# A change to a kernel

A Trainium2 kernel in raw Bass. Each change is traced through the code before it is run; then its result is given, and at the end why.

## The inputs

From the reference program:

~~~python
D_MODEL = 1024
BATCH = 1
SEQ = 512
DEPTH = 1
PLE_DIM = 256
NSA_HEADS = 8
NSA_KV_GROUPS = 2
NSA_REP = NSA_HEADS // NSA_KV_GROUPS
NSA_HEAD_DIM = 64
NSA_WIDTH = NSA_HEADS * NSA_HEAD_DIM
CMP_BLOCK = 32
CMP_STRIDE = 16
SEL_BLOCK = 64
N_SEL = 16
WINDOW = 512
SEL_Q_CHUNK = 16
MLA_HEADS = 8
Q_LORA = 256
KV_LORA = 128
QK_NOPE = 64
QK_ROPE = 32
V_DIM = 64
MLA_WIDTH = MLA_HEADS * V_DIM
ROPE_THETA = 10000.0
MAX_POS_OFFSET = 4096
D_FF = 2816
CONV_WIDTH = 3
Q_BLOCK = 128
EPS = 1e-6
NEG = -1e30
BIG = 1e9
IN_SIZES = (NSA_WIDTH, 6 * NSA_KV_GROUPS * NSA_HEAD_DIM, 3 * NSA_HEADS, Q_LORA, KV_LORA, QK_ROPE, 2 * D_MODEL)
N_IN = NSA_WIDTH + 6 * NSA_KV_GROUPS * NSA_HEAD_DIM + 3 * NSA_HEADS + Q_LORA + KV_LORA + QK_ROPE + 2 * D_MODEL
D_MIX = D_MODEL
HEAD_DIM = 64
D_HYENA = D_MIX // 2
D_FOURIER = D_MIX - D_HYENA
N_HYENA_HEADS = D_HYENA // HEAD_DIM
N_FOURIER_GROUPS = D_FOURIER // HEAD_DIM
N_MIX_HEADS = N_HYENA_HEADS + N_FOURIER_GROUPS
SHORT_CONV = 3
def setup_inputs(seed=0):
    out = dict(first_inputs(seed))
    for name, value in second_inputs(seed + 1).items():
        if name != "x":
            out[name + "_2"] = value
    return out
def setup_inputs(seed=0):
    import zlib
    import numpy as np
    out = dict(_drawn_inputs(seed))
    spreads = {}
    factors = {'nsa_pos_k': 5.247,
     'nsa_ck_b1': 8.0,
     'nsa_cv_b1': 3.381,
     'b_conv': 2.717,
     'norm1_g_2': 3.368,
     'conv_b_2': 3.219,
     'f_b_in_2': 4.641,
     'f_b_mid_2': 3.717,
     'f_freq_2': 5.31,
     'mix_g_2': 4.229,
     'norm2_g_2': 4.277,
     'b_group_2': 4.987,
     'b_router_2': 7.997,
     'final_g_2': 2.947}
    for name, (base, spread) in spreads.items():
        noise = np.random.default_rng([zlib.crc32(name.encode()), seed]).standard_normal(out[name].shape)
        drawn = base * np.exp(spread * noise) if base else spread * noise
        out[name] = jnp.asarray(drawn.astype(out[name].dtype))
    for name, factor in factors.items():
        out[name] = (out[name] * factor).astype(out[name].dtype)
    return out
~~~

## The kernel

This version passes the check below. Parts that the changes do not touch are left out, as marked.

~~~python
from contextlib import ExitStack
import numpy as np
import concourse.bass as bass
from concourse import mybir
F32 = mybir.dt.float32
F32R = mybir.dt.float32r
BF16 = mybir.dt.bfloat16
I32 = mybir.dt.int32
ALU = mybir.AluOpType
ACT = mybir.ActivationFunctionType
AX = mybir.AxisListType
P = 128
T = 512
NT = T // P
# ... lines 15 to 34 left out
HALVES = [slice(0, CHUNK // 2), slice(CHUNK // 2, CHUNK)]
HALVED = 3
LAST_QUARTERS = [slice(CHUNK // 2, 3 * CHUNK // 4), slice(3 * CHUNK // 4, CHUNK)]
# ... lines 38 to 78 left out
PLACE_FREE = {"up": [("w_used", W_O)], "ple": [("w_used", W_DOWN)], "pgate": [("w_used", W_DOWN), ("up_g", NF)], "in2": [("w_used", W_PLE), ("rows_low", 8 + NF)]}
# ... lines 80 to 90 left out
COLS = [("g_pre_mix", 8), ("g_pre_ffn", 8), ("norm1", 8), ("norm2", 8), ("mix_g", 8), ("g_q", 2), ("g_kv", 1),
        ("w_conv", 3 * 2 * NF), ("b_conv", 2 * NF), ("conv_w", 3 * 12), ("conv_b", 12), ("b1k", 1), ("b1v", 1),
        ("w2k", 64), ("w2v", 64), ("pos_k", 32), ("pos_v", 32), ("f_b_in", 1), ("f_freq", 3), ("f_b_mid", 2),
        ("f_w_in", 64), ("f_w_mid", 128), ("r_bias", 36)]
# ... lines 95 to 106 left out
    _at += _w
N_CST = _at
SLOPES = [2.0 ** (-(h + 1)) for h in range(HEADS)]
# ... lines 110 to 116 stand in the diff
xg_in idx_in lg_done
spare_in at_in at_out gathers moe_x fin_y""".split()
NORMS = ["n1", "n2", "n3", "n4", "n5"]
# ... lines 120 to 131 left out
def build(nc, W, EX, x, cols, csts, cmp_tab, pos, grows, pT, fconst, fwout, decay, frow, out):
    ctx = ExitStack()
    with ctx:
# ... lines 135 to 142 left out
        S = {n: sem(n) for n in SEMS}
# ... lines 144 to 149 left out
        pb = ctx.enter_context(nc.psum_tensor("banks", [P, 8, 512], F32))
# ... lines 151 to 161 left out
        X = sb("resid", [P, NT, D])
# ... lines 163 to 167 left out
        arena_r, arena = two_views("arena", [P, ARENA])
        fifth_r, fifth_home = two_views("fifth_home", [P, 3584])
# ... lines 170 to 173 left out
        def col(name, a=0, w=1):
            o = COL[name][0] + a
            return colt[:, o:o + w]
        def cs(name):
            return cst[:, CST[name][0]:CST[name][1]]
        def ar(off, n):
            return arena[:, off:off + n]
# ... lines 181 to 236 left out
        side_high, side_low = [fifth_r[:, at:at + 2 * T].rearrange("p (k t) -> p k t", k=2) for at in (1024, 2560)]
# ... lines 238 to 240 left out
        def plain(ap):
            return ap.bitcast(F32)
# ... lines 243 to 256 left out
        def parts(name, m):
# ... lines 258 to 260 left out
            elif (name, m) == ("merge", 0):
                place = fifth_r[:, 0:2048]
# ... lines 263 to 269 left out
        def high_act(act, name, m):
# ... lines 271 to 291 left out
            nc.scalar.activation(parts(name, m)[:, 0, :], tile(tile_n), ACT.Copy).then_inc(S["w_high"], 1)
# ... lines 293 to 296 left out
        def low_pool(pool, name, first=0, end=None):
            for m in range(first, SPLIT[name][1] if end is None else end):
                tile_n = SPLIT[name][0] + m
                w = parts(name, m)
                pool.wait_ge(S["w_high"], MADE.index(tile_n) + 1)
                nc.gpsimd.tensor_tensor(w[:, 1, :], tile(tile_n), plain(w[:, 0, :]), ALU.subtract).then_inc(S["w_low"], 1)
# ... lines 303 to 309 left out
        def rows_act(act, k):
            act.wait_ge(S["mg_ev"], ND)
            rows_free(act, "w_o", k)
            nc.scalar.activation(split_rows("w_o", k)[:, 0, :], mT[:, k, :], ACT.Copy).then_inc(S["h_high"], 1)
        def split_dve(dve, chain, name, src, first=0, end=None):
            for k in range(first, SPLIT[name][1] if end is None else end):
                high, low = [split_rows(name, k)[:, v, :] for v in range(2)]
# ... lines 317 to 321 left out
                nc.vector.tensor_tensor(low, src[:, k, :], plain(high), ALU.subtract).then_inc(S["rows_low"], 1)
        def split_features(pe, name, m, bank, high, low, turn, first=0):
            w = parts(name, m)
            n = MADE.index(SPLIT[name][0] + m) + 1
            if m != first:
                pe.wait_ge(S["w_high"], n)
                for k in range(ND):
                    for part, b in enumerate((high, low)):
# ... lines 330 to 337 left out
            for k in range(ND):
                pe.wait_ge(S["hT_low"], ND * turn + k + 1)
                for part, b in enumerate((high, low)):
# ... lines 341 to 356 left out
        def split_tokens(pe, name, done, pairs, ready, high=None, low=None, order=None, tail=2):
            base, K, _ = SPLIT[name]
            def one(k, i, terms=((0, 0), (0, 1), (1, 0))):
# ... lines 360 to 363 left out
                else:
                    f = order[k] if order else k
                    u = [high[:, f, i * P:(i + 1) * P], low[:, f, i * P:(i + 1) * P]]
# ... lines 367 to 431 left out
        def tile(n):
            return ring[:, slot(n), :]
# ... lines 434 to 455 left out
        vCS = ar(20480, 4096).rearrange("p (f w c) -> p f w c", f=4, w=2)
        Kn = ar(26624, 512)
        KA = [turns_pm[:, 0, 0, :], sums_pm[:, 0, 1, :], turns_pm[:, 0, 2, :], sums_pm[:, 0, 0, :]]
# ... lines 459 to 467 stand in the diff
        y_high, y_low = [ar_r(off, D) for off in (24576, 25600)]
        sil = ar(26624, 512)
        router = st[:, 16:16 + 36 * ND]
# ... lines 471 to 497 left out
        RT = ar(22528, 1536)
# ... lines 499 to 508 left out
        def row_bank(half, k):
            return 6 if half else 2 + k // 2
# ... lines 511 to 536 left out
            before, count, first, tiles = BANKS[stage]
            return (S["w_used"], tiles) if j == count - 1 else (S["tf_mm"], 1)
        def by_halves(b):
            return isinstance(b, int) and b >= N_PAIR - HALVED
# ... lines 541 to 553 stand in the diff
            low_pool(pool, "in2", 11, 12)
            pool.wait_ge(S["pool_chain"], 2)
            TT(absb[0], absb[0], absb[2], ALU.add).then_inc(S["pool_chain"], 1)
            low_pool(pool, "in2", 12)
# ... lines 558 to 561 left out
            TT(zt[:, :, :], zt[:, :, :], by_channel(fbias), ALU.mult).then_inc(S["pool_chain"], 1)
            low_pool(pool, "out2", 0, 2)
            tr_wait(pool, "x0")
            pool.wait_ge(S["hn_y"], NT)
# ... lines 566 to 572 stand in the diff
                TT(YA[:, g, :], prod[n % 2][:, 0, :], prod[n % 2][:, 1, :], ALU.subtract)
                TT(YB[:, g, :], prod[n % 2][:, 2, :], prod[n % 2][:, 3, :], ALU.add).then_inc(S["y_ready"], 1)
            pool.wait_ge(S["pool_chain"], 6)
            low_pool(pool, "out2", 2, 4)
            pool.wait_ge(S["hn_y"], 2 * NT)
            low_pool(pool, "out2", 4)
            for i in range(NT):
                pool.wait_ge(S["row_ready"], i + 1)
                pool.dma_start(rows[i * P:(i + 1) * P, :], row_place[i]).then_inc(S["rows_st"] if i < 2 else S["side_in"], 16)
# ... lines 582 to 586 left out
            pool.wait_ge(S["side_in"], 80)
            pool.wait_ge(S["idx_in"], 1)
            def gather(at):
                pool.indirect_dma_start(out=Xg, out_offset=None, in_=rows,
                                        in_offset=bass.IndirectOffsetOnAxis(ap=at, axis=0),
# ... lines 592 to 621 left out
        def expert_stream(sp):
# ... lines 623 to 631 left out
            sp.wait_ge(S["flt_mm"], 3 + NT + 1)
# ... lines 633 to 658 left out
            sp.wait_ge(S["side_in"], 80)
            spare_in(1, (0, 1))
            for base, whole, last in ((0, "ex_gate", 1), (2, "ex_up", 1), (4, "ex_down", 2)):
                for q in range(4):
                    part = slice(1024 * q, 1024 * q + 1024)
# ... lines 664 to 708 left out
            for half in range(2):
                at = slice(512 * half, 512 * half + 512)
                sp.wait_ge(S["fin_y"], NT + half)
                sp.dma_start(out[T - P:T, at], X[:, NT - 1, at]).then_inc(S["out_st"], 16)
            sp.wait_ge(S["out_st"], 16 * (NT + 1))
        def second_pe(pe):
            used = S["w_used"]
            pe.wait_ge(S["pg_sig"], 1)
            keep_turning(pe, 12, 0)
            pe.wait_ge(S["pg_sig"], NT)
            tr_pe(pe, "n3", xn, NT, ND, ready=S["norm_xn"], before=2 * NT, between=(18, 22))
            def in2_step(n):
                if 4 <= n < 8:
                    pe.wait_ge(S["in2_f"], n - 3)
                elif n >= 8:
                    pe.wait_ge(S["in2_conv"], n - 7)
# ... lines 725 to 733 left out
            def two_halves(bank, basis, u):
                for e in range(2):
                    r = slice(e * ROWS, (e + 1) * ROWS)
                    last = nc.tensor.matmul(pb[r, bank, :], basis[:, r], u[e], start=True, stop=True)
                return last
# ... lines 739 to 756 stand in the diff
            in2_step(1)
            in2_step(2)
            filter_layer(1)
# ... lines 760 to 765 left out
            filter_out(1)
            in2_step(7)
            filter_out(2)
            filter_out(3)
# ... lines 770 to 783 stand in the diff
            pe.wait_ge(S["in2_conv"], 12)
            for m in range(4):
                if m == 2:
                    tr_wait(pe, "z")
# ... lines 788 to 897 left out
            def logits_back(p):
                pe.wait_ge(S["n4_ev_dve"], NT + p + 1)
                pe.wait_ge(S["n4_ev_act"], NT + p + 1)
                for e in range(2):
                    at = slice(64 * e, 64 * e + 36)
# ... lines 903 to 970 left out
            def slot_weights():
                for j in range(2 * NT):
                    pe.wait_ge(S["slot_ready"], 4 + 3 * NT + j)
                    last = nc.tensor.matmul(pb[:, 5, 0:P], plain(slot_row_r[:, j, :]), slot_value[:, j, :], start=(j == 0), stop=(j == 2 * NT - 1))
# ... lines 975 to 1004 left out
            def product(b, c, bank, done):
                both_in(b, c)
                for k in range(ND):
# ... lines 1008 to 1021 left out
                    for e in range(2):
                        r = slice(e * ROWS, (e + 1) * ROWS)
# ... lines 1024 to 1035 left out
            def down(b):
# ... lines 1037 to 1042 left out
                for h in range(2):
                    if h and by_halves(b):
                        second_halves_in(b, 4)
                    for k in range(4):
                        if isinstance(b, int) and b == N_PAIR - 1 and h and k == 2:
                            last_quarters_in()
                        for e in range(2):
                            r = slice(e * ROWS, (e + 1) * ROWS)
# ... lines 1051 to 1118 left out
        def second_act(act):
            tr_act(act, "n3", hT_r, ND, "norm1")
            for n in range(16):
# ... lines 1122 to 1125 left out
                if m < 12:
                    nc.scalar.activation(uc[:, m, :], pb[:, n % 4, :], ACT.Identity, scale=col("conv_w", 12 + m),
                                         bias=col("conv_b", m)).then_inc(S["in2_lin"], 1)
                else:
# ... lines 1130 to 1139 stand in the diff
                        nc.scalar.activation(absb[i][:, 512:1024], HB[:, i, :], ACT.Abs).then_inc(S["flt_act"], 1)
            tr_act(act, "z", zt, NT, bank0=4)
            for m in range(4):
                for q in range(2):
                    formed(act, "channel", 2 * m + q)
                    nc.scalar.activation(vCS[:, q::2, :, m * P:(m + 1) * P],
                                         pb[:, 2 * m + q, :].rearrange("p (f w c) -> p f w c", f=2, w=2), ACT.Copy)\
                        .then_inc(S["tf_act"], 1)
            for f in range(4):
                formed(act, "time", f)
                nc.scalar.activation(YF[:, f, :], pb[:, f, :], ACT.Copy)
                nc.scalar.activation(ysq_f[:, f, :], pb[:, f, :], ACT.Square).then_inc(S["hn_sq_f"], 1)
            high_act(act, "out2", 0)
            def filter_copies(first, end):
                spectrum = (KA[0], Kn, KB[0], KA[1], KB[1], KA[2], KB[2], KA[3], KB[3])
                for j in range(first, end):
                    formed(act, "filter", max(j, 1))
                    nc.scalar.activation(spectrum[j], pb[:, 5 + j % 3, :], ACT.Copy).then_inc(S["tf_act"], 1)
            def head_roots(turn, half):
                act.wait_ge(S["hn_ms"], turn)
                nc.scalar.activation(hnr[:, half], hns[:, half], ACT.Sqrt, scale=1.0 / 64, bias=cs("eps")).then_inc(S["hn_rt"], 1)
            filter_copies(0, 3)
            tr_act(act, "x0", x0t, NT)
            head_roots(1, slice(32, 64))
# ... lines 1164 to 1166 left out
            def y2_copy(b):
                act.wait_ge(S["turned"], TURNS["y2"][0] + (b + 4) % 8 + 1)
                nc.scalar.activation(y2_dst(y2_high(b), b), y2_src(b), ACT.Copy, scale=col("mix_g", b)).then_inc(S["copied_act"], 1)
            for b in (4, 5, 6, 7):
                y2_copy(b)
            for j in range(4):
                formed(act, "inverse", 2 * j + 1)
                nc.scalar.activation(V[:, j, :], pb[:, (2 * j + 5) % 8, :], ACT.Copy).then_inc(S["tf_act"], 1)
# ... lines 1175 to 1179 left out
            head_roots(2, slice(0, 16))
            head_roots(3, slice(16, 32))
# ... lines 1182 to 1192 left out
            def x_turned(i):
                act.wait_ge(S["n4_tr"], 2 * i + 2)
                nc.scalar.activation(xT[i][:, 4:8, :], pb[:, 2 * i + 1, :].rearrange("p (k c) -> p k c", k=4), ACT.Copy)\
                    .then_inc(S["n4_ev_act"], 1)
            def logits_out(p):
                act.wait_ge(S["n4_tr"], 2 * NT + p + 1)
                nc.scalar.activation(LT[0:36, p, :], pb[0:36, 4 * p, 0:P], ACT.Copy).then_inc(S["n4_ev_act"], 1)
            def scale_row(i):
                act.wait_ge(S["norm_xn"], 3 * NT + i + 1)
                nc.scalar.activation(row_place[i], X[:, i, :], ACT.Copy, scale=rms_columns("n4", i)[2]).then_inc(S["row_ready"], 1)
# ... lines 1203 to 1222 left out
            for k in range(4):
# ... lines 1224 to 1227 left out
                last = nc.scalar.activation(XT[:, k, :], pb[:, row_bank(0, k), k * P:(k + 1) * P], ACT.Copy, scale=gain2[:, k:k + 1])
                last.then_inc(S["rt_exp"] if k < 3 else S["x_ev_act"], 1)
            act.wait_ge(S["slot_ready"], NT + 3)
            nc.scalar.activation(slot_row_r[:, :, :], row16, ACT.Copy).then_inc(S["rt_exp"], 1)
            def rows_act(b):
                act.wait_ge(S["x_tr"], b * 2 + 2)
                for k in range(4):
                    last = nc.scalar.activation(XT[:, 4 + k, :], pb[:, 7, k * P:(k + 1) * P], ACT.Copy,
# ... lines 1236 to 1240 left out
            def hidden_act(b):
                act.wait_ge(S["h_tr"], b + 1)
                nc.scalar.activation(hbT[:, :, :], pb[:, 2, :].rearrange("p (k c) -> p k c", k=4), ACT.Copy).then_inc(S["h_ev"], 1)
            def result_act(b, p):
                if isinstance(b, int) and b == 0:
                    act.wait_ge(S["p_ready"], 1)
                for h in range(2):
                    act.wait_ge(S["ex_down"], b * 2 + h + 1)
                    nc.scalar.activation(y_high[:, h * 512:(h + 1) * 512], pb[:, 3 + h, :], ACT.Copy, scale=p).then_inc(S["y_hi"], 1)
# ... lines 1250 to 1285 left out
        def second_dve(dve, chain):
            def L(ins):
                link(dve, chain, ins)
            TT, TS, STT = nc.vector.tensor_tensor, nc.vector.tensor_scalar, nc.vector.scalar_tensor_tensor
            tr_split_dve(dve, "n3", hT_r, in2_low, S["hT_low"], gain="norm1")
# ... lines 1291 to 1299 stand in the diff
                bank = 4 + 2 * (i % 2)
                TT(HF[:, i, :], pb[:, bank, :], decs[:, i, :], ALU.mult)
                ins = TT(HB[:, i, :], pb[:, bank + 1, :], decs[:, i, :], ALU.mult)
                if i == 0:
                    L(ins)
                    ins = nc.vector.memset(HB[0:1, 0, :], 0.0)
                ins.then_inc(S["flt_dve"], 1)
            def convolve(n):
                m = IN2_ORDER[n]
                dve.wait_ge(S["in2_lin"], n - 3)
                u = pb[:, n % 4, :]
                L(STT(out=uc[:, m, 1:T], in0=u[:, 0:T - 1], scalar=col("conv_w", m), in1=uc[:, m, 1:T],
                      op0=ALU.mult, op1=ALU.add))
                STT(out=uc[:, m, 0:T - 1], in0=u[:, 1:T], scalar=col("conv_w", 24 + m), in1=uc[:, m, 0:T - 1],
                    op0=ALU.mult, op1=ALU.add).then_inc(S["in2_conv"], 1)
                if m >= 8:
                    dve.wait_ge(S["in2_conv"], n - 3)
                    TT(uc[:, m - 4, :], uc[:, m - 4, :], uc[:, m, :], ALU.mult).then_inc(S["z_ready"], 1)
            def eighths(sums, turns, first, third):
# ... lines 1319 to 1321 left out
                L(STT(out=sums[2], in0=turns[1], scalar=HALF_ROOT, in1=third, op0=ALU.mult, op1=ALU.subtract))
                L(TT(turns[1], turns[0], turns[1], ALU.add))
                STT(out=turns[0], in0=turns[0], scalar=2.0, in1=turns[1], op0=ALU.mult, op1=ALU.subtract)\
# ... lines 1325 to 1327 left out
            dve.wait_ge(S["in2_f"], 4)
            by_part = uF.rearrange("p m (k c) -> p k m c", k=4)
            TT(f_even[:, 0:2, :, :], by_part[:, 0:2, :, :], by_part[:, 2:4, :, :], ALU.add)
            L(TT(f_even[:, 2:4, :, :], by_part[:, 0:2, :, :], by_part[:, 2:4, :, :], ALU.subtract))
            TT(f_sum[:, 0, :, :], f_even[:, 0, :, :], f_even[:, 1, :, :], ALU.add)
            TT(f_sum[:, 1, :, :], f_even[:, 0, :, :], f_even[:, 1, :, :], ALU.subtract).then_inc(S["mixed"], 1)
# ... lines 1334 to 1351 stand in the diff
            convolve(11)
            dve.wait_ge(S["flt_mm"], 3 + NT + 1)
            L(nc.vector.reciprocal(rsum_b, pb[:, 4, :]))
            TS(rsum_b, rsum_b, 2.0 / (2 * T), None, ALU.mult).then_inc(S["flt_dve"], 1)
# ... lines 1356 to 1361 left out
            L(TT(turns_z[:, 2:4, :], zt[:, 0:2, :], zt[:, 2:4, :], ALU.subtract))
# ... lines 1363 to 1365 left out
            def head_sums(half, squares):
                nc.vector.tensor_reduce(hns[:, half], squares.rearrange("p i (h c) -> p (i h) c", c=64), AX.X, ALU.add)\
                    .then_inc(S["hn_ms"], 1)
            def head_inverses(turn, half):
                dve.wait_ge(S["hn_rt"], turn)
                L(nc.vector.reciprocal(hni[:, half], hnr[:, half]))
# ... lines 1372 to 1375 left out
            head_sums(slice(32, 64), ysq_f)
            tr_dve(dve, "x0", x0t, NT)
            head_inverses(1, slice(32, 64))
            for i in range(NT):
                heads(YF, i, 32 + 8 * i)
            def y2_lows(b, copied, count):
                dve.wait_ge(copied, copies_before("y2")[copied is S["copied_dve"]] + count)
                STT(out=y2_dst(out2_low[:, b, :], b), in0=y2_src(b), scalar=col("mix_g", b), in1=y2_dst(plain(y2_high(b)), b),
                    op0=ALU.mult, op1=ALU.subtract).then_inc(S["hT_low"], 1)
            def y2_split(b, count):
                dve.wait_ge(S["turned"], TURNS["y2"][0] + (b + 4) % 8 + 1)
                TS(y2_dst(y2_high(b), b), y2_src(b), col("mix_g", b), None, ALU.mult).then_inc(S["copied_dve"], 1)
# ... lines 1388 to 1401 left out
            for q in range(2):
                dve.wait_ge(S["tf_act"], 17 + q + 1)
                TT(even[:, q, :], pb[:, 4 + 2 * q, :], V[:, q, :], ALU.add)
                TT(even[:, 2 + q, :], pb[:, 4 + 2 * q, :], V[:, q, :], ALU.subtract).then_inc(S["combined"], 1)
# ... lines 1406 to 1411 left out
            TT(odd[:, 1, :], pb[:, 0, :], V[:, 2, :], ALU.subtract)
# ... lines 1413 to 1416 left out
            L(TT(odd[:, 3, :], pb[:, 2, :], V[:, 3, :], ALU.subtract))
# ... lines 1418 to 1421 left out
            L(TT(odd[:, 3, :], odd[:, 2, :], odd[:, 1, :], ALU.subtract))
# ... lines 1423 to 1427 left out
            head_sums(slice(0, 16), ysq_h[:, 0:2, :])
            dve.wait_ge(S["hn_sq_h"], 4)
            head_sums(slice(16, 32), ysq_h[:, 2:4, :])
            head_inverses(2, slice(0, 16))
            heads(YH, 0, 0)
            heads(YH, 2, 8)
            head_inverses(3, slice(16, 32))
# ... lines 1435 to 1453 left out
            L(nc.vector.tensor_copy(gain2, col("norm2", 0, ND)))
            w36 = router.rearrange("p (k c) -> p k c", c=36)
            dve.wait_ge(S["cols_in"], 32)
            TT(w36, w36, col("norm2", 0, ND).unsqueeze(2).broadcast_to([P, ND, 36]), ALU.mult).then_inc(S["rt_lg"], 1)
# ... lines 1458 to 1472 left out
            def scaled_logits(p):
                dve.wait_ge(S["lg_done"], p + 1)
                for i in (2 * p, 2 * p + 1):
                    last = STT(out=lg[:, i, :], in0=pb[:, 2 * i, 0:36], scalar=rstd[:, i:i + 1], in1=col("r_bias", 0, 36),
# ... lines 1477 to 1488 left out
            def first_of(src, n, iota, best, mark, low):
# ... lines 1490 to 1492 left out
                L(nc.vector.tensor_reduce(low, mark, AX.X, ALU.min))
            gbest, low, gmark = RT[:, 312:316], RT[:, 316:320], by_t(336, 4)
            first_of(glog, 4, cs("giota"), gbest, gmark, low)
            L(TT(gmark, gmark, low.unsqueeze(2).broadcast_to(b4), ALU.subtract))
# ... lines 1497 to 1503 left out
            def choose(c, best):
                low = number[:, 4 * c:4 * c + 4]
                first_of(masked, 32, cs("eiota"), best, mark, low)
                TT(sel[:, c, :, :], mark, low.unsqueeze(2).broadcast_to([P, NT, 32]), ALU.is_equal).then_inc(S["sel_ready"], 1)
# ... lines 1508 to 1522 left out
            TT(two, best2, best1, ALU.subtract).then_inc(S["rt_g"], 1)
            TT(differences, glog, gbest.unsqueeze(2).broadcast_to(b4), ALU.subtract).then_inc(S["rt_g"], 1)
# ... lines 1525 to 1568 left out
            def rest_of_y(b, p):
                for h in range(2):
                    dve.wait_ge(S["y_hi"], b * 2 + h + 1)
                    STT(out=y_low[:, h * 512:(h + 1) * 512], in0=pb[:, 3 + h, :], scalar=p, in1=plain(y_high[:, h * 512:(h + 1) * 512]),
                        op0=ALU.mult, op1=ALU.subtract).then_inc(S["y_lo"], 1)
            def add_pair(b, tiles, banks=PLACE):
                for i in tiles:
# ... lines 1576 to 1579 left out
                    half = X[:, i, :].rearrange("p (b c) -> p b c", b=2)
                    TT(half, half, pb[:, first:second + 1:second - first, :], ALU.add).then_inc(S["added"], 1)
# ... lines 1582 to 1586 left out
            TS(idx[:, 0:FIRST], pb[:, 5, 0:FIRST], float(T), None, ALU.add).then_inc(S["idx_in"], 1)
# ... lines 1588 to 1728 left out
        def _(pool):
# ... lines 1730 to 1742 left out
            pool.dma_start(fifth_home[:, 2560:3584], pT).then_inc(S["side_in"], 16)
# ... lines 1744 to 1747 left out
            nc.gpsimd.tensor_tensor(q_first, q_first, crossed[0], ALU.subtract).then_inc(S["q_rope"], 1)
# ... lines 1749 to 1753 left out
            for u in range(N_UNIT):
# ... lines 1755 to 1763 left out
                if u in (24, 25):
                    half = slice(512 * (u - 24), 512 * (u - 24) + 512)
# ... lines 1766 to 1858 left out
        def tr_pe(pe, n, src, A, B, bank0=0, ready=None, before=0, between=()):
# ... lines 1860 to 1865 left out
            for a, b in order:
                if n == "n2" and a == 0 and b == 4:
                    pe.wait_ge(S["ple_ev"], 1)
# ... lines 1869 to 1885 left out
        def tr_split_dve(dve, n, high, low, done, B=ND, gain=None, bank0=0):
            for b in range(B):
                turned, g = pb[:, bank0 + b, :], col(gain, b) if gain else 1.0
                dve.wait_ge(S["copied_act"], copies_before(n)[0] + b + 1)
                nc.vector.scalar_tensor_tensor(out=low[:, b, :], in0=turned, scalar=g, in1=plain(high[:, b, :]),
                                               op0=ALU.mult, op1=ALU.subtract).then_inc(done, 1)
# ... lines 1892 to 1904 left out
        def _(pe):
# ... lines 1906 to 2095 left out
            pe.wait_ge(S["side_in"], 16)
# ... lines 2097 to 2099 left out
            for h in range(2):
# ... lines 2101 to 2103 left out
                last.then_inc(*((used, 2) if h else (S["ple_mm"], 1)))
# ... lines 2105 to 2111 left out
            split_tokens(pe, "down", S["post_mm"], ((2, 3), (0, 1)), lambda q: pe.wait_ge(S["up_g"], NF - 1 + q))
            pe.wait_ge(S["w_low"], MADE.index(W_PLE + 1) + 1)
            for i in range(1, NT):
# ... lines 2115 to 2121 left out
                last.then_inc(*((S["ple_mm"], 1) if i < NT - 1 else (used, 2)))
            pe.wait_ge(S["post_x"], 2 * NT)
            for b in range(ND):
                pe.wait_ge(S["ple_ev"], b // 2 + 1)
# ... lines 2126 to 2128 left out
            split_tokens(pe, "pgate", S["pg_mm"], ((0, 1), (2, 3)), lambda q: pe.wait_ge(S["hT_low"], 3 * ND + 4 * q + 4),
# ... lines 2130 to 2132 left out
        def _(act):
# ... lines 2134 to 2155 left out
            for i in range(NT):
                act.wait_ge(S["w_used"], W_PROJ_V)
                nc.scalar.activation(cqkv[:, i, :], pb[:, i, 0:416], ACT.Copy).then_inc(S["proj_mla_ev"], 1)
            high_at(act, W_CMP - 1)
            act.wait_ge(S["mla_stat"], 1)
            nc.scalar.activation(ropet[:, 0:128], ropet[:, 128:256], ACT.Sin).then_inc(S["mla_func"], 1)
# ... lines 2162 to 2164 left out
            nc.scalar.activation(gates[:, :, :], pb[:, 4:8, 256:280], ACT.Copy).then_inc(S["proj_v_ev"], 1)
            nc.scalar.activation(Vsw[:, :, :], pb[:, 4:8, 0:256], ACT.Copy).then_inc(S["proj_v_ev"], 1)
            for b in range(3):
                act.wait_ge(S["mla_tr"], b + 1)
                nc.scalar.activation(cqT[:, b, :], pb[:, b, :], ACT.Copy,
                                     scale=col("g_q", b) if b < 2 else col("g_kv")).then_inc(S["mla_tr_ev"], 1)
# ... lines 2171 to 2173 left out
            nc.scalar.activation(gk[:, 0:31], pb[:, 4, 0:31], ACT.Gelu_apprx_tanh, bias=col("b1k")).then_inc(S["cmp_gelu"], 1)
# ... lines 2175 to 2181 left out
            nc.scalar.activation(kTm[DH:QK, 4, :], pb[DH:QK, 7, :], ACT.Copy).then_inc(S["mla_act"], 1)
            for j, bank in enumerate((2, 3, 4, 0)):
                act.wait_ge(S["mla_up"], 2 + j)
                nc.scalar.activation(qTm[:, j, :], pb[:, bank, :], ACT.Copy, scale=QK_SCALE).then_inc(S["mla_act"], 1)
            def v_up(i):
                act.wait_ge(S["mla_up"], 6 + i)
                nc.scalar.activation(Vm[:, i, :], pb[:, (7, 1, 2, 3)[i], :], ACT.Copy).then_inc(S["mla_act"], 1)
# ... lines 2189 to 2192 left out
            for j, bank in enumerate((6, 5)):
                act.wait_ge(S["mla_up"], 10 + j)
                nc.scalar.activation(kTm[:, j, :], pb[:, bank, :], ACT.Copy).then_inc(S["mla_act"], 1)
            for g in range(2):
                act.wait_ge(S["cs_pe"], g + 2)
                nc.scalar.activation(PcT[:, g, :], pb[:, 2 + g, :], ACT.Copy).then_inc(S["cs_act"], 1)
# ... lines 2199 to 2207 left out
            def copy_turned(u):
# ... lines 2209 to 2214 left out
                nc.scalar.activation(PTs[:, u % 2, 1, 0:nk], pb[:, 5, 0:nk], ACT.Copy).then_inc(S["at_ev_act"], 1)
            for u in range(N_UNIT):
# ... lines 2217 to 2219 left out
                if u == 0:
                    for pr in range(2):
                        act.wait_ge(S["cs_pe"], pr + 4)
                        nc.scalar.activation(O_nsa[:, pr, :], pb[:, 4 + pr, :], ACT.Copy).then_inc(S["cs_act"], 1)
                if u == 22:
                    high_act(act, "merge", 0)
                if u in (45, 46):
                    act.wait_ge(S["at_o"], 6)
                    for k in range(2 * (u - 45), 2 * (u - 45) + 2):
                        nc.scalar.activation(nsa_high[:, k, :], O_nsa[:, k, :], ACT.Copy).then_inc(S["nsa_hi"], 1)
# ... lines 2230 to 2232 left out
            for k in range(4):
                nc.scalar.activation(mla_high[:, k, :], O_mla[:, k, :], ACT.Copy).then_inc(S["mla_hi"], 1)
            for k in range(ND):
                nc.scalar.activation(h_high[:, k, :], hT[:, k, :], ACT.Copy).then_inc(S["h_high"], 1)
# ... lines 2237 to 2251 left out
            for m, (n, i) in enumerate(IN_TURN):
# ... lines 2253 to 2255 left out
                else:
                    if i == NT - 1:
                        for h in range(2):
                            act.wait_ge(*((S["w_used"], W_UP) if h else (S["ple_mm"], 1)))
                            last = nc.scalar.activation(E_first[:, h * 512:(h + 1) * 512], pb[:, 4 + h, :], ACT.Copy)
                        last.then_inc(S["ple_ev"], 1)
# ... lines 2262 to 2269 left out
            def conv_last(j, w):
# ... lines 2271 to 2274 left out
                if j >= 2:
                    act.wait_ge(S["up_g"], j - 1)
                nc.scalar.activation(cva[:, j % 2, w, :], pb[:, 2 * (j % 4) + w, :], ACT.Identity,
                                     scale=col("w_conv", 2 * 2 * NF + m), bias=col("b_conv", m)).then_inc(S["up_conv"], 1)
            for j in range(NF):
# ... lines 2280 to 2282 left out
                nc.scalar.activation(ga[:, j % 2, :], cva[:, j % 2, 0, :], ACT.Gelu_apprx_tanh).then_inc(S["up_gelu"], 1)
# ... lines 2284 to 2292 left out
            for i in range(1, NT):
                product(act, S["ple_mm"], 0, i, W_PGATE - 1)
                nc.scalar.activation(E[:, i, :], pair(i), ACT.Copy).then_inc(S["ple_ev"], 1)
# ... lines 2296 to 2300 left out
            def gate(i):
                product(act, S["pg_mm"], 0, i, W_IN2 - 1)
                nc.scalar.activation(Gs[:, i, :], pair(i), ACT.Sigmoid).then_inc(S["pg_sig"], 1)
# ... lines 2304 to 2330 left out
        def _(dve):
            chain = [0]
            def L(ins):
                link(dve, chain, ins)
# ... lines 2335 to 2523 left out
            for j in range(NF):
                if j == NF - 1:
                    dve.wait_ge(S["up_g"], 2)
# ... lines 2527 to 2537 left out
                dve.wait_ge(S["up_gelu"], j + 1)
                nc.vector.tensor_tensor(gT[:, j, :], ga[:, j % 2, :], cva[:, j % 2, 1, :], ALU.mult).then_inc(S["up_g"], 1)
            dve.wait_ge(S["up_g"], NF)
            split_dve(dve, chain, "down", gT, 2, 12)
            dve.wait_ge(S["side_in"], 16)
# ... lines 2543 to 2550 left out
            def gated(i):
                dve.wait_ge(S["pg_sig"], i + 1)
# ... lines 2553 to 2582 left out
def reduce_angle(L, nc, ang, turns, red):
    L(nc.vector.tensor_scalar(turns, ang, 1.0 / TWO_PI, ROUND, ALU.mult, ALU.add))
    L(nc.vector.tensor_scalar(turns, turns, ROUND, None, ALU.subtract))
    L(nc.vector.scalar_tensor_tensor(out=red, in0=turns, scalar=-TWO_PI_A, in1=ang, op0=ALU.mult, op1=ALU.add))
    L(nc.vector.scalar_tensor_tensor(out=red, in0=turns, scalar=-TWO_PI_B, in1=red, op0=ALU.mult, op1=ALU.add))
    L(nc.vector.scalar_tensor_tensor(out=red, in0=turns, scalar=-TWO_PI_C, in1=red, op0=ALU.mult, op1=ALU.add))
PI_LOW = 3.1415925025939941
def constants():
# ... lines 2591 to 2599 left out
    c["q_scale"] = np.repeat((DH ** -0.5 / slopes).reshape(2, 4), 64, axis=0)
# ... lines 2601 to 2607 left out
    c["token"] = np.stack([first_of_tile, p[:, None] + 0 * first_of_tile], axis=2).reshape(P, -1)
    c["code"] = 4.0 * (np.arange(N_EXP) // 2)[None, :] - np.where(p == 0, (ROWS - 1) / 2, 0.0)[:, None]
    csts = np.concatenate([c[n].astype(f32) for n, _ in CSTS], axis=1)
# ... lines 2611 to 2614 left out
def transforms():
# ... lines 2616 to 2620 left out
    def row(*blocks):
        return np.concatenate(blocks, axis=1).astype(f32)
    a0 = angles(np.concatenate([8 * f1[:64], 8 * f1[:64] + 4]), N)
    R, I = np.cos(a0), np.sin(a0)
# ... lines 2625 to 2643 left out
def filter_tables():
# ... lines 2645 to 2648 left out
    z = np.concatenate([t, np.cos(f * w), -np.sin(f * w)], axis=-1)
# ... lines 2650 to 2658 left out
def kernel(**a):
# ... lines 2660 to 2676 left out
    vv = by_rows(np.concatenate([w_in[:, 896:1024], w_in[:, 1152:1280], w_in[:, gate_cols]], axis=1))
    for m in range(3):
        put(vv[:, 3 * m:3 * m + 3], W_PROJ_V, m)
    for w, name in enumerate(("nsa_ck_w1", "nsa_cv_w1")):
        w1 = a[name][0].reshape(32, 64, 64).transpose(1, 0, 2)
        w1 = np.concatenate([w1, w1], axis=0)
        for half in range(2):
            put(w1[:, 16 * half:16 * half + 16], W_CMP, 2 * w + half)
    uq = a["mla_w_uq"][0].reshape(-1, HEADS, QK)
    uq = [uq[:, :, DH:DH + 16], uq[:, :, DH + 16:], uq[:, paired, :DH]]
    uq = by_rows(np.concatenate([v.reshape(2 * P, -1) for v in uq], axis=1))
# ... lines 2688 to 2690 left out
    put(np.concatenate([ukv[:, paired, :DH].reshape(P, -1), ukv[:, :, DH:].reshape(P, -1)], axis=1), W_UKV, 0)
    for m in range(ND):
        s = slice(m * P, m * P + P)
        at = [MERGE_ORDER.index((m, w)) for w in range(3)]
# ... lines 2695 to 2697 left out
        put(np.concatenate(both, axis=1), W_MERGE, at[2])
    for name, at in (("w_o", W_O), ("w_down", W_DOWN), ("w_ple", W_SIDE), ("w_ple", W_PLE), ("w_ple_gate", W_PGATE), ("w_out_2", W_OUT2)):
# ... lines 2700 to 2710 left out
    for at, tiles in transforms():
        for m, t in enumerate(tiles):
            put(t, at, m)
    put(by_rows(np.concatenate([a["w_group_2"][0], a["w_router_2"][0].transpose(1, 0, 2).reshape(D, 32)], axis=1)), W_ROUTE, 0)
# ... lines 2715 to 2719 left out
    twice = lambda v: np.concatenate([v, v], axis=0)
    low = lambda v: np.concatenate([v, np.zeros((P - v.shape[0], v.shape[1]), f32)], axis=0)
    c = {"g_pre_mix": vec(a["g_pre_mix"][0]), "g_pre_ffn": vec(a["g_pre_ffn"][0]), "norm1": vec(a["norm1_g_2"][0]),
         "norm2": vec(a["norm2_g_2"][0]), "mix_g": vec(a["mix_g_2"][0]), "g_q": vec(a["mla_g_q"][0]),
         "g_kv": vec(a["mla_g_kv"][0]), "w_conv": vec(a["w_conv"][0].reshape(-1)), "b_conv": vec(a["b_conv"][0]),
         "conv_w": vec(a["conv_w_2"][0].reshape(-1)), "conv_b": vec(a["conv_b_2"][0]),
# ... lines 2726 to 2732 stand in the diff
    csts, cmp_tab = constants()
    ins = {"stream": W, "experts": EX.reshape(3 * N_EXP, P, CHUNK), "x": a["x"][0], "cols": cols, "csts": csts, "cmp_tab": cmp_tab,
           "pos": np.ascontiguousarray(a["positions"][0].reshape(NT, P).T),
           "grows": np.stack([np.broadcast_to(v, (P, D)) for v in (a["g_post_mix"][0], a["g_post_ffn"][0], a["g_ple"][0],
# ... lines 2737 to 2743 stand in the diff
    for n, v in ins.items():
        v = ins[n] = np.ascontiguousarray(v)
        ap[n] = nc.dram_tensor(n, v.shape, mybir.dt.from_np(v.dtype), kind="ExternalInput").ap()
    out = nc.dram_tensor("out", (T, D), F32, kind="ExternalOutput").ap()
    build(nc, ap["stream"], ap["experts"], ap["x"], ap["cols"], ap["csts"], ap["cmp_tab"], ap["pos"], ap["grows"],
          ap["pT"], ap["fconst"], ap["fwout"], ap["decay"], ap["frow"], out)
    r = run_bass_kernel_spmd(nc, [ins], core_ids=[0])
    return r.results[0]["out"].reshape(1, T, D)
~~~

## The check

Each version is built for the chip and then run in the instruction-level simulator with its race detector on. The run must end, and the outputs must be finite and agree with the reference within bounds. A version can fail by a data race, a semaphore race, a deadlock, NaN or inf, wrong values, a read of memory that it has not written, or a refusal by the build. The simulator fills memory that was never written with NaN and refuses most reads of bytes that still belong to an earlier tile.

## Change 1, to the kernel above

~~~diff
--- before.py
+++ after.py
@@ -110,7 +110,7 @@
 SEMS = """p3_prod rms_ss rms_rt half_ss norm_half norm_xn post_mm post_g post_x turned copied_dve copied_act
 w_used w_high w_low rows_low hT_low nsa_hi nsa_lo mla_hi mla_lo mask_in at_rinv at_scaled h_high h_back cols_in x_in0 x_in1 x_in2 x_in3 tab_in g_in decay_in out_st
 dve_chain proj_fm_ev proj_mla_ev proj_v_ev cmp_blocks cmp_gelu cmp_kv cmp_ready mla_stat mla_func mla_norm mla_tr mla_tr_ev mla_up mla_dve mla_act q_rope shift_in qk_in cs_pe cs_act cs_dve at_s at_max at_exp at_tr at_ev_dve at_ev_act at_pv at_o mg_sig mg_ev up_conv up_dve
-up_gelu up_g ple_mm ple_ev pg_mm pg_sig in2_lin in2_conv in2_f z_ready side_in flt_mm flt_act flt_dve
+up_gelu up_g ple_mm ple_ev pg_mm pg_sig in2_lin in2_conv in2_f z_ready side_in flt_mm flt_act flt_dve fws_low
 mixed tf_mm tf_act prod_ready y_ready combined yh_dve pool_chain hn_sq_f hn_sq_h hn_ms hn_rt hn_y
 wo2_mm wo2_x n4_tr n4_ev_dve n4_ev_act rt_lg rt_g rt_exp row_ready gate_part rows_st xg_zero slot_ready sel_ready rank_mm counts_out
 over_ready x_tr x_ev_dve x_ev_act ex_gate ex_up ex_down ex_sig ex_hid h_tr h_ev y_hi y_lo spread p_ready placed placed_first added
@@ -459,9 +459,10 @@
         KB = [turns_pm[:, 0, 1, :], sums_pm[:, 0, 3, :], turns_pm[:, 0, 3, :], sums_pm[:, 0, 2, :]]
         YA = ar3(2048, 4, CH)
         YB = ar3(10240, 4, CH)
-        fws = ar(4096, 1024)
-        fzs = ar(5120, 512)
-        farg, fturn, fred, fh = [ar(512 * q, 512)[0:64, :] for q in range(4)]
+        fws, fw_last = ar(4096, 1024), ar(5120, P)
+        fzs = ar(5120 + P, 512)
+        farg, fturn, fred, fh = [ar(512 * q, 512) for q in range(4)]
+        fws_high, fws_lows, fh_split = fifth_r[:, 0:1024], fifth_r[0:64, 1024:2048], fifth_r[:, 3072:3584]
         Xg = ar(20480, D)
         XT = ar3(22528, ND, P)
         hbT = ar3(23552, 4, P)
@@ -541,13 +542,16 @@
         def second_pool(pool):
             TT = nc.gpsimd.tensor_tensor
             pool.wait_ge(S["p3_prod"], NT)
-            pool.dma_start(fws[0:64, :], fwout).then_inc(S["side_in"], 16)
+            pool.dma_start(ar(4096, 1024 + P), fwout).then_inc(S["side_in"], 16)
             pool.dma_start(fzs, fconst).then_inc(S["side_in"], 16)
             pool.wait_ge(S["post_x"], 3 * NT)
             pool.dma_start(ar(14336, 2048), decay).then_inc(S["decay_in"], 16)
             pool.dma_start(fbias, frow).then_inc(S["decay_in"], 16)
-            low_pool(pool, "in2", 2, 10)
-            pool.wait_ge(S["flt_act"], 3 + NT)
+            low_pool(pool, "in2", 2, 7)
+            pool.wait_ge(S["flt_act"], 4)
+            TT(fws_lows, fws[0:64, :], plain(fws_high[0:64, :]), ALU.subtract).then_inc(S["fws_low"], 1)
+            low_pool(pool, "in2", 7, 10)
+            pool.wait_ge(S["flt_act"], 5 + NT)
             TT(absb[0], absb[0], absb[1], ALU.add).then_inc(S["pool_chain"], 1)
             low_pool(pool, "in2", 10, 11)
             TT(absb[2], absb[2], absb[3], ALU.add).then_inc(S["pool_chain"], 1)
@@ -566,7 +570,7 @@
             pool.wait_ge(S["pool_chain"], 4)
             TT(zt[:, :, :], zt[:, :, :], x0t[:, :, :], ALU.mult).then_inc(S["pool_chain"], 1)
             pool.wait_ge(S["pool_chain"], 5)
-            pool.wait_ge(S["flt_dve"], 8)
+            pool.wait_ge(S["flt_dve"], 9)
             TT(x0t[:, :, :], x0t[:, :, :], by_channel(rsum_b), ALU.mult).then_inc(S["pool_chain"], 1)
             for n, g in enumerate(SIGNAL_ORDER):
                 pool.wait_ge(S["prod_ready"], n + 1)
@@ -739,18 +743,20 @@
             def filter_layer(q):
                 if q:
                     pe.wait_ge(S["flt_act"], q)
-                    w, u = col("f_w_mid", 64 * (q - 1), 64)[0:64, :], fh
+                    w, u = col("f_w_mid", 0, 64)[0:64, :] if q == 1 else fw_last[0:64, :], fh[0:64, :]
                 else:
                     pe.wait_ge(S["side_in"], 48)
                     w, u = col("f_w_in", 0, 64)[0:33, :], fzs[0:33, :]
-                nc.tensor.matmul(pb[0:64, 5 + q, :], w, u, start=True, stop=True).then_inc(S["flt_mm"], 1)
+                nc.tensor.matmul(pb[0:64 if q < 2 else P, 5 + q, :], w, u, start=True, stop=True).then_inc(S["flt_mm"], 1)
             def filter_out(i):
-                pe.wait_ge(S["flt_act"], 3)
-                if i >= 2:
-                    pe.wait_ge(S["flt_dve"], 3 + i - 1)
+                if i == 0:
+                    pe.wait_ge(S["fws_low"], 1)
+                pe.wait_ge(S["flt_dve"], 4 + max(i - 1, 0))
+                at = slice(i * P, (i + 1) * P)
                 for h in range(2):
-                    last = nc.tensor.matmul(pb[:, 4 + 2 * (i % 2) + h, :], fh[:, i * P:(i + 1) * P], fws[0:64, h * 512:(h + 1) * 512],
-                                            start=True, stop=True)
+                    half = slice(h * 512, (h + 1) * 512)
+                    nc.tensor.matmul(pb[:, 4 + 2 * (i % 2) + h, :], fh_split[:, at], fws_high[:, half], start=True, stop=False)
+                    last = nc.tensor.matmul(pb[:, 4 + 2 * (i % 2) + h, :], fh_split[0:64, at], fws_lows[:, half], start=False, stop=True)
                 last.then_inc(S["flt_mm"], 1)
             in2_step(0)
             filter_layer(0)
@@ -770,14 +776,14 @@
             for n in range(8, 14):
                 in2_step(n)
             pe.wait_ge(S["pool_chain"], 3)
-            pe.wait_ge(S["flt_dve"], 3 + NT)
+            pe.wait_ge(S["flt_dve"], 4 + NT)
             for h in range(2):
                 last = nc.tensor.matmul(pb[:, 4, :], cs("ones"), absb[0][:, h * 512:(h + 1) * 512], start=(h == 0), stop=(h == 1))
             last.then_inc(S["flt_mm"], 1)
             in2_step(14)
             in2_step(15)
             pe.wait_ge(S["z_ready"], 4)
-            pe.wait_ge(S["flt_dve"], 8)
+            pe.wait_ge(S["flt_dve"], 9)
             tr_pe(pe, "z", uc[:, 4:8, :], 4, NT, bank0=4)
             arrived(pe, W_CHAN)
             pe.wait_ge(S["mixed"], 1)
@@ -1130,10 +1136,16 @@
                     nc.scalar.activation(uF[:, m - 12, :], pb[:, n % 4, :], ACT.Copy).then_inc(S["in2_f"], 1)
                 if n in (1, 3, 5):
                     act.wait_ge(S["flt_dve"], n // 2 + 1)
-                    nc.scalar.activation(fh, fred, ACT.Sin).then_inc(S["flt_act"], 1)
+                    r = slice(0, 64 if n < 5 else P)
+                    nc.scalar.activation(fh[r, :], fred[r, :], ACT.Sin).then_inc(S["flt_act"], 1)
+                if n == 3:
+                    act.wait_ge(S["side_in"], 48)
+                    nc.scalar.activation(fws_high, fws, ACT.Copy).then_inc(S["flt_act"], 1)
+                if n == 5:
+                    nc.scalar.activation(fh_split, fh, ACT.Copy).then_inc(S["flt_act"], 1)
                 if n == 7:
                     for i in range(NT):
-                        act.wait_ge(S["flt_dve"], 3 + i + 1)
+                        act.wait_ge(S["flt_dve"], 4 + i + 1)
                         if i >= 2:
                             act.wait_ge(S["flt_mm"], 3 + NT)
                         nc.scalar.activation(absb[i][:, 0:512], HF[:, i, :], ACT.Abs)
@@ -1291,9 +1303,13 @@
             def filter_angle(q):
                 dve.wait_ge(S["flt_mm"], q + 1)
                 b = col("f_b_in") if q == 0 else col("f_b_mid", q - 1)
-                L(TS(farg, pb[0:64, 5 + q, :], b[0:64, :], col("f_freq", q)[0:64, :], ALU.add, ALU.mult))
-                reduce_angle(L, nc, farg, fturn, fred)
-                TS(fred, fred, PI_LOW, -PI_LOW, ALU.min, ALU.max).then_inc(S["flt_dve"], 1)
+                r = slice(0, 64 if q < 2 else P)
+                L(TS(farg[r, :], pb[r, 5 + q, :], b[r, :], col("f_freq", q)[r, :], ALU.add, ALU.mult))
+                reduce_angle(L, nc, farg[r, :], fturn[r, :], fred[r, :])
+                TS(fred[r, :], fred[r, :], PI_LOW, -PI_LOW, ALU.min, ALU.max).then_inc(S["flt_dve"], 1)
+            def filter_lows():
+                dve.wait_ge(S["flt_act"], 5)
+                TT(fh_split[64:P, :], fh[64:P, :], plain(fh_split[64:P, :]), ALU.subtract).then_inc(S["flt_dve"], 1)
             def filter_rows(i):
                 dve.wait_ge(S["decay_in"], 32)
                 dve.wait_ge(S["flt_mm"], 3 + i + 1)
@@ -1334,18 +1350,19 @@
             convolve(4)
             filter_angle(2)
             convolve(5)
+            filter_lows()
             convolve(6)
             filter_rows(0)
             filter_rows(1)
             convolve(7)
             filter_rows(2)
             filter_rows(3)
-            dve.wait_ge(S["flt_dve"], 3 + NT)
+            dve.wait_ge(S["flt_dve"], 4 + NT)
             TT(sums_pm[:, 0, :, :], HF[:, :, :], HB[:, :, :], ALU.add)
             L(TT(sums_pm[:, 1, :, :], HF[:, :, :], HB[:, :, :], ALU.subtract))
             convolve(8)
             convolve(9)
-            dve.wait_ge(S["flt_act"], 3 + NT)
+            dve.wait_ge(S["flt_act"], 5 + NT)
             TT(turns_pm[:, :, 0:2, :], sums_pm[:, :, 0:2, :], sums_pm[:, :, 2:4, :], ALU.add)
             L(TT(turns_pm[:, :, 2:4, :], sums_pm[:, :, 0:2, :], sums_pm[:, :, 2:4, :], ALU.subtract))
             convolve(10)
@@ -2726,7 +2743,7 @@
          "b1k": twice(a["nsa_ck_b1"][0][:, None]), "b1v": twice(a["nsa_cv_b1"][0][:, None]),
          "w2k": twice(a["nsa_ck_w2"][0]), "w2v": twice(a["nsa_cv_w2"][0]),
          "pos_k": twice(a["nsa_pos_k"][0].T), "pos_v": twice(a["nsa_pos_v"][0].T),
-         "f_b_in": low(a["f_b_in_2"][0][:, None]), "f_freq": low(a["f_freq_2"][0].T), "f_b_mid": low(a["f_b_mid_2"][0].T),
+         "f_b_in": low(a["f_b_in_2"][0][:, None]), "f_freq": np.tile(a["f_freq_2"][0].T, (2, 1)), "f_b_mid": np.tile(a["f_b_mid_2"][0].T, (2, 1)),
          "f_w_in": low(a["f_w_in_2"][0]), "r_bias": np.broadcast_to(np.concatenate([a["b_group_2"][0], a["b_router_2"][0].reshape(-1)]), (P, 36)),
          "f_w_mid": low(a["f_w_mid_2"][0].transpose(1, 0, 2).reshape(64, 128))}
     cols = np.concatenate([c[n] for n, _ in COLS], axis=1)
@@ -2737,7 +2754,7 @@
                                                              a["norm2_g_2"][0], a["final_g_2"])]),
            "pT": np.ascontiguousarray(by_rows(np.ascontiguousarray(a["p"][0, 0].T))).reshape(P, -1)}
     ins["fconst"], ins["decay"] = filter_tables()
-    ins["fwout"] = a["f_w_out_2"][0]
+    ins["fwout"] = np.tile(np.concatenate([a["f_w_out_2"][0], *[a["f_w_mid_2"][0, 1]] * 2], axis=1), (2, 1))
     ins["frow"] = np.broadcast_to(a["f_bias_2"][0], (P, CH))
     nc = bacc.Bacc("TRN2", target_bir_lowering=False, num_devices=1, dynamic_dma_scratch_size=2048)
     ap = {}
~~~

### Trace

**Step 1. The hunks in order.**
- SEMS: adds `fws_low`.
- Buffers: `fws` stays at arena 4096..5120. `fw_last` is 5120..5248. `fzs` moves to 5248..5760. `farg, fturn, fred, fh` go from 64 to 128 partitions at 0..2048. `fws_high`, `fws_lows` and `fh_split` are F32R views in `fifth_r` at 0..1024, 1024..2048 (64 partitions) and 3072..3584.
- Pool: the DMA of `fwout` is now [128, 1152]. `low_pool` in2 2..10 is cut at 7, with a wait on `flt_act` 4 and a subtract raising `fws_low`. The later wait becomes 5 + NT, and `flt_dve` 8 becomes 9.
- PE: layer 2 writes 128 partitions of bank 7. `filter_out` issues two matmuls per half and has new waits. `flt_dve` thresholds rise by one.
- ACT: Sin at n = 1, 3, 5 (128 partitions at 5), a copy to `fws_high` at n = 3, a copy to `fh_split` at n = 5, and abs waits of 4 + i + 1.
- DVE: `filter_angle` covers 128 partitions at q = 2, `filter_lows` is new, and thresholds move.
- Host: `f_freq`, `f_b_mid` and `fwout` are tiled to 128 rows.

**Step 2. Shapes and values.** `f_w_out_2` is [64, 1024], and two [64, 64] copies of the last middle layer make 1152 columns. The tile gives [128, 1152], which matches `ar(4096, 1024 + P)`. Layer 2 uses `fw_last[0:64, :]`, K = 64 and M = 128, so output rows 64..127 repeat rows 0..63. Bias and frequency are tiled, so `fh` holds the same value in both halves.

In `filter_out` the first matmul, K = 128, gives high·Whigh plus low·Whigh. The second, K = 64, adds high·Wlow. That is a proper three-term split. Each half has its own bank with `start=True` then `start=False`, N = 512, one bank. The arithmetic holds.

**Step 3. `flt_act` values.** ACT increments: n = 1 Sin gives 1; n = 3 Sin gives 2 and the weight copy 3; n = 5 Sin gives 4 and the `fh` copy 5; the four abs pairs give 9 = 5 + NT. PE `filter_layer(1)` waits for 1 and `filter_layer(2)` for 2, both the right Sin. Pool waits for 4, past the weight copy at 3. The later waits for 9 in Pool and DVE match.

**Step 4. `flt_dve` values.** Angles give 1, 2, 3, `filter_lows` 4, the four `filter_rows` 5..8, and the `rsum_b` scale 9. `filter_out(0)` and (1) wait for 4, (2) for 5, (3) for 6. Banks 4/5 are thus freed by `filter_rows(0)` and banks 6/7 by `filter_rows(1)`. Abs i waits for 5 + i. The waits for 4 + NT = 8 and for 9 agree. Whether an omitted line also waits on these semaphores is not visible.

**Step 5. Can the new Pool wait deadlock?** Pool makes lows 2..6, then waits for `flt_act` 4, which is ACT's Sin at n = 5. That needs PE in2 step 5 and `filter_angle(2)`. Step 5 needs low 5, already issued; low 7 is not needed. DVE runs `filter_angle(2)`, `convolve(5)`, `filter_lows`. `convolve(5)` waits for `in2_lin` 2, which ACT raises before its n = 5 Sin. `filter_out(0)` sits in partly omitted lines, but it already depended on that same Sin. No cycle appears in what is printed.

**Step 6. Memory.** Is `fifth_r` free when `fws_high` is written? Its printed users are merge part 0, the pT split and the side operands, all consumed by PE before the n3 turns that ACT has followed. The in2 parts' places are in omitted lines. The arena range 5632..5760, newly reached by the `fzs` DMA, also has no printed owner. Neither yields a finding.

**Step 7. Cross-engine order of the new operands.** `fws_lows` reads `fws` and `fws_high[0:64]` on Pool after `flt_act` 4. PE takes it after `fws_low` 1. `fh_split[64:P]` is rewritten by DVE after `flt_act` 5, and PE waits for `flt_dve` 4, which follows it. The in-place subtract is elementwise with identical patterns. `fws` is not overwritten by abs 2 and 3; they wait for `flt_mm` 3 + NT, which follows PE's wait on `fws_low`. These hold. All operands are SBUF for Pool, as it requires.

**Step 8. Same-engine neighbours on ACT.** At n = 5 the code runs:
`nc.scalar.activation(fh[r, :], fred[r, :], ACT.Sin).then_inc(S["flt_act"], 1)` with r = 0..128,
and directly afterwards
`nc.scalar.activation(fh_split, fh, ACT.Copy).then_inc(S["flt_act"], 1)`.

The `if n == 3` block between them is not entered. The copy reads `fh`, all 128 partitions by 512 columns, which the previous ACT instruction writes. Is there an `act.wait_ge(S["flt_act"], 4)`? None is printed; the lines are contiguous in the hunk.

Does the FIFO queue close this? Strict FIFO gives issue order only. The Trainium skill's VectorE page reports a same-engine read-after-write without a semaphore returning stale tail columns, and a ScalarE accumulator output read stale by the next operation. It treats a semaphore as needed. The surrounding code follows this too: Pool waits on its own `pool_chain` before re-reading `absb[0]`, and DVE waits on `flt_dve` before reading its own `HF`/`HB`, with `L(...)` between dependent operations. Before the change, `fh` was read only by PE, behind `flt_act`.

So the write and read of `fh` (arena 1536..2048) are unordered.

**Step 9. The other additions.** The n = 3 copy reads `fws`, a DMA product, after `side_in` 48, and shares nothing with the Sin before it. On DVE, `filter_angle` links its chain; the last step of `reduce_angle` is linked before the clamp. `filter_lows` reads ACT products behind a wait. On Pool, the subtract shares no bytes with its `low_pool` neighbours as printed. Only the Sin/Copy pair is bare.

**Step 10. Weighing.** Counts, shapes, banks and the split arithmetic hold. The one fault is certain on every schedule: ACT's copy of `fh` follows the Sin that writes it with no completion wait. The race detector should report it at the n = 5 step, before any value is compared. The forecast is a data race.

Verdict before the run: it fails with a data race (chance of passing: 8 in 100).

### Result

The version failed with a data race.

~~~text
RaceCondition: Single-core race (core 0)
READ(arena) without proper synchronization with prior op WRITE(arena) which is Activation instruction #524, but this READ is only synchronized with Activation instructions through #521.
Prior Instruction I-10683 : ACT Activation wait:S[flt_dve]>=3 out=[dt.float32@arena_set+1536:[[27264, 128], [1, 512]]] in=[dt.float32@arena_set+1024:[[27264, 128], [1, 512]], 0, 1, 0] func=ActivationFunctionType.Sin  update:S[flt_act]++1
Current Instruction I-10684 : ACT Activation out=[dt.float32r@fifth_home_r_set+3072:[[3584, 128], [1, 512]]] in=[dt.float32@arena_set+1536:[[27264, 128], [1, 512]], 0, 1, 0] func=ActivationFunctionType.Copy  update:S[flt_act]++1
~~~

## Trying a fix

Step 8 found this fault. I-10683 (ACT #524) is the n = 5 Sin that writes `fh` at arena 1536 and raises `flt_act` to 4; I-10684 is the `fh_split` copy, synchronized only through #521. It needs `flt_act` 4 before the read.

~~~diff
--- before.py
+++ after.py
@@ -1143,4 +1143,5 @@
                     nc.scalar.activation(fws_high, fws, ACT.Copy).then_inc(S["flt_act"], 1)
                 if n == 5:
+                    act.wait_ge(S["flt_act"], 4)
                     nc.scalar.activation(fh_split, fh, ACT.Copy).then_inc(S["flt_act"], 1)
                 if n == 7:
~~~

The count of 4 is reached by the Sin itself: two Sins, the weight copy, then this Sin. The copy raises 5, so the wait cannot block itself and no threshold moves. DVE and Pool waits stay valid. The remaining risk is a second fault behind the first: other owners of the `fifth_r` ranges and the owners of arena 5632..5760 before these writes are in omitted lines. The printed orders hold, so passing is the likelier outcome. Chance of passing: 76 in 100.

The patched version passed the check.

The run confirms that the added wait was all the check asked for, and that the counts and buffers of the change hold with it; the patched version was not run on a chip. The wait cures the fault: the copy starts only after the Sin's own increment. It gives up any overlap of these two activations and no part of the change. The forecast's doubt over unprinted owners is settled for this check.

## Why change 1 failed

The deciding rule comes from the check's message: program order on ACT does not order a read after a write. The Trainium skill's VectorE page agrees: same-engine read-after-write came back stale without a semaphore, including a ScalarE accumulator output. Its ScalarE page measures back-to-back ACTIVATEs overlapping by about 93 ns; this exact pair was not run on a chip. In the old kernel the printed readers of `fh` were on PE, behind `flt_act` waits.

The trace in hindsight. Step 8 decided it: it refused FIFO order as a completion guarantee. The counts of steps 3 and 4 hold on a recount, with `flt_dve` at 4 after `filter_lows`, 8 after the rows and 9 after `rsum_b`; `fzs` ends at 5760. Step 6 leaned on unprinted placement, and so did step 7, whose words "`fws` is not overwritten by abs 2 and 3" need the omitted `absb` addresses. The patched version passes with the same buffers, increments and Pool wait for 4, which settles the doubts of steps 4 to 7 for the simulator only. The check found no second fault behind the first.

To carry over. When a change makes an engine read a buffer that one of its own earlier instructions writes, look for a wait between the two that shows the writer has completed, on ScalarE as much as on VectorE. It may count the writer's own increment or one that is ordered after the writer's completion. The place to look first is a buffer whose readers were formerly on another engine, as here.
